# A change to a kernel

A Trainium2 kernel in raw Bass. Each change is traced through the code before it is run; then its result is given, and at the end why.

## The inputs

From the reference program:

~~~python
D_MODEL = 1024
BATCH = 1
SEQ = 256
DEPTH = 2
HEAD_DIM = 64
SB_HEADS = (3 * D_MODEL) // (8 * HEAD_DIM)
FOX_HEADS = (3 * D_MODEL) // (8 * HEAD_DIM)
SB_DIM = SB_HEADS * HEAD_DIM
FOX_DIM = FOX_HEADS * HEAD_DIM
POOL_WINDOWS = (2, 4, 8, 16)
POOL_DIM = D_MODEL // 4
POOL_GROUP = POOL_DIM // len(POOL_WINDOWS)
MIX_DIM = SB_DIM + FOX_DIM + POOL_DIM
SPLIT_POINTS = [SB_DIM, 2 * SB_DIM, 3 * SB_DIM,
                3 * SB_DIM + FOX_DIM, 3 * SB_DIM + 2 * FOX_DIM, 3 * SB_DIM + 3 * FOX_DIM,
                3 * SB_DIM + 3 * FOX_DIM + FOX_HEADS]
C_IN = 3 * SB_DIM + 3 * FOX_DIM + FOX_HEADS + POOL_DIM
Q_BLOCK = 128
MEM_LEN = 256
XA_HEADS = 4
XA_HEAD_DIM = D_MODEL // XA_HEADS
D_FF = ((8 * D_MODEL // 3 + 255) // 256) * 256
N_EXPERTS = 8
TOP_K = 2
MOE_BLOCK = 256
N_DENSE = (DEPTH + 1) // 2
N_MOE = DEPTH // 2
EPS = 1e-6
kernel_name = 'hymba_sb_fox_pool_moe_trunk'
_drawn_inputs = setup_inputs
def setup_inputs(seed: int = 0) -> dict:
    key = jax.random.key(seed)
    ks = jax.random.split(key, 26)
    f32 = jnp.float32
    def nrm(k, shape, fan_in):
        return jax.random.normal(k, shape, f32) * (fan_in ** -0.5)
    def gain(k, shape):
        return 1.0 + 0.05 * jax.random.normal(k, shape, f32)
    return {
        'x': jax.random.normal(ks[0], (BATCH, SEQ, D_MODEL), f32),
        'mem': jax.random.normal(ks[1], (BATCH, MEM_LEN, D_MODEL), f32),
        'mix_norm_pre': gain(ks[2], (DEPTH, D_MODEL)),
        'mix_norm_post': gain(ks[3], (DEPTH, D_MODEL)),
        'w_in': nrm(ks[4], (DEPTH, D_MODEL, C_IN), D_MODEL),
        'b_forget': 2.0 + 0.5 * jax.random.normal(ks[5], (DEPTH, FOX_HEADS), f32),
        'pool_w': nrm(ks[6], (DEPTH, len(POOL_WINDOWS), POOL_GROUP, POOL_GROUP), POOL_GROUP),
        'pool_scale': 1.0 + 0.1 * jax.random.normal(ks[7], (DEPTH, POOL_DIM), f32),
        'w_out': nrm(ks[8], (DEPTH, MIX_DIM, D_MODEL), MIX_DIM),
        'xa_norm_pre': gain(ks[9], (DEPTH, D_MODEL)),
        'xa_norm_post': gain(ks[10], (DEPTH, D_MODEL)),
        'mem_norm': gain(ks[11], (DEPTH, D_MODEL)),
        'xa_wq': nrm(ks[12], (DEPTH, D_MODEL, D_MODEL), D_MODEL),
        'xa_wkv': nrm(ks[13], (DEPTH, D_MODEL, 2 * D_MODEL), D_MODEL),
        'xa_wo': nrm(ks[14], (DEPTH, D_MODEL, D_MODEL), D_MODEL),
        'ffn_norm_pre': gain(ks[15], (DEPTH, D_MODEL)),
        'ffn_norm_post': gain(ks[16], (DEPTH, D_MODEL)),
        'dense_w_gate': nrm(ks[17], (N_DENSE, D_MODEL, D_FF), D_MODEL),
        'dense_w_up': nrm(ks[18], (N_DENSE, D_MODEL, D_FF), D_MODEL),
        'dense_w_down': nrm(ks[19], (N_DENSE, D_FF, D_MODEL), D_FF),
        'router_w': nrm(ks[20], (N_MOE, D_MODEL, N_EXPERTS), D_MODEL),
        'moe_w_gate': nrm(ks[21], (N_MOE, N_EXPERTS, D_MODEL, D_FF), D_MODEL),
        'moe_w_up': nrm(ks[22], (N_MOE, N_EXPERTS, D_MODEL, D_FF), D_MODEL),
        'moe_w_down': nrm(ks[23], (N_MOE, N_EXPERTS, D_FF, D_MODEL), D_FF),
    }
def setup_inputs(seed=0):
    import zlib
    import numpy as np
    out = dict(_drawn_inputs(seed))
    spreads = {}
    factors = {}
    for name, (base, spread) in spreads.items():
        noise = np.random.default_rng([zlib.crc32(name.encode()), seed]).standard_normal(out[name].shape)
        drawn = base * np.exp(spread * noise) if base else spread * noise
        out[name] = __import__('jax').numpy.asarray(drawn.astype(out[name].dtype))
    for name, factor in factors.items():
        out[name] = (out[name] * factor).astype(out[name].dtype)
    return out
~~~

## The kernel

This version passes the check below. Parts that the changes do not touch are left out, as marked.

~~~python
from contextlib import ExitStack, nullcontext
import numpy as np
import concourse.bass as bass
from concourse import mybir
ALU = mybir.AluOpType
ACT = mybir.ActivationFunctionType
AX_X = mybir.AxisListType.X
F32 = mybir.dt.float32
F32R = mybir.dt.float32r
I32 = mybir.dt.int32
U32 = mybir.dt.uint32
P = 128
D = 1024
SEQ = 256
DEPTH = 2
KT = D // P
TT = SEQ // P
HD = 64
HEADS = 6
# ... lines 20 to 23 left out
FF = 2816
FFC = 256
STEPS = FF // FFC
FPS = FFC // P
EXPERTS = 8
# ... lines 29 to 36 left out
SPLIT = 3
PIECE = KT * FFC
PIECE_DMAS = 2
NORMS = 7
PIECES = 30
MIXER = 3 * STEPS
HALF_BLOCK = P // 2
# ... lines 44 to 49 stand in the diff
TURNED_BEFORE = {("out", 6): "memT", ("xv", 2): "xaT"}
ORDER = [(name, i) for name, count in STAGES if name not in TURNED_BEFORE.values() for i in range(count)]
for _before, _name in TURNED_BEFORE.items():
    _at = ORDER.index(_before)
    ORDER[_at:_at] = [(_name, i) for i in range(COUNT[_name])]
SPLIT_STAGES = ("mixT", "pool", "memT", "xaT", "ffT")
# ... lines 56 to 68 left out
C_STRICT, C_MIN, C_CAUSAL = 640, 1024, 1408
C_IOTA, C_INV, C_EPS, C_TWICE, C_FOLD, C_END = 1792, 2048, 2560, 2561, 2689, 2817
# ... lines 71 to 92 left out
def build(nc, a, out, consts_dram):
    with ExitStack() as ctx:
        def sb(name, shape, dt=F32):
            return ctx.enter_context(nc.sbuf_tensor(name, shape, dt))
        def sem(name):
            return ctx.enter_context(nc.semaphore(name))
        banks = ctx.enter_context(nc.psum_tensor("banks", [P, BANKS, HALF], F32))
# ... lines 100 to 103 left out
        rows = sb("rows", [P, 2, 2 * KT * SEQ], F32R)
        res = sb("res", [P, TT, D])
        cst = sb("cst", [P, C_END])
# ... lines 107 to 121 left out
        eT_low = sb("eT_low", [P, GROUPS, SEQ], F32R)
        after_heads = sb("after_heads", [P, 4096])
# ... lines 124 to 135 left out
        def view(t, at, *dims):
            n = int(np.prod(dims))
            flat = t[:, at:at + n]
            if len(dims) == 1:
                return flat
            if len(dims) == 2:
                return flat.rearrange("p (a b) -> p a b", a=dims[0])
            return flat.rearrange("p (a b c) -> p a b c", a=dims[0], b=dims[1])
# ... lines 144 to 164 left out
        y_sb = view(after_heads, 0, 2, D)
        inner = view(after_heads, 2048, 2, WIDE)
        place_g = view(after_heads, 3072, TT, SEQ)
        spread = view(after_heads, 3584, 2, SEQ)
        gpre = after_heads[:, 0:D]
        xT = view(after_heads, D, KT, SEQ)
        eT_high = eT[:, :, :]
# ... lines 172 to 193 left out
        first = view(small, 80, TT, 8)
        second = view(small, 96, TT, 8)
        chosen = view(small, 112, TT, 8)
        gate = view(small, 144, TT, 8)
# ... lines 198 to 207 left out
        half_more = view(small, 320, 8)
# ... lines 209 to 217 left out
        low_ready = sem("low_ready")
# ... lines 219 to 241 left out
        mixed = sem("mixed")
        silu_ready = sem("silu_ready")
        hidden_ready = sem("hidden_ready")
        hidden_turned = sem("hidden_turned")
        hT_half, hT_ready = sem("hT_half"), sem("hT_ready")
        gpre_in, router_ready = sem("gpre_in"), sem("router_ready")
        row_gained, row_high, row_low = sem("row_gained"), sem("row_high"), sem("row_low")
        rows_out = sem("rows_out")
        gate_whole, up_whole = sem("gate_whole"), sem("up_whole")
        y_act, y_dve = sem("y_act"), sem("y_dve")
        logits_full = sem("logits_full")
# ... lines 253 to 258 stand in the diff
        sum_full, sum_added = sem("sum_full"), sem("sum_added")
        out_done = sem("out_done")
        def tile(layer, stage, i=0):
            return 1 + PER_LAYER * layer + ORDER.index((stage, i))
        def after(layer, stage):
            return tile(layer, stage, COUNT[stage] - 1) + 1
        def wait_moved(eng, n):
# ... lines 266 to 276 left out
        def wait_used(eng, layer, c, r):
            start = first_piece(layer)
            p = c - start - SPLIT
            if p < 0:
                if layer:
                    eng.wait_ge(mixed, layer * MIXER + p + 1)
# ... lines 283 to 286 left out
            if p >= PIECES or not isinstance(r, int) or r:
                eng.wait_ge(mixed, r * RAW + (c - SPLIT - before_mixer(layer) + 1))
        def weights(at, *dims):
            return view(w_high[:, at, :], 0, *dims), view(w_low[:, at, :], 0, *dims)
        def norm(layer, j):
            return NORMS * layer + (j + 1 if j else 0)
        def split_tile(layer, stage, i):
# ... lines 294 to 297 left out
            parts = []
            for j in range(2):
                d = 2 * i + j
                g = GAIN_OF[stage] + KT * layer + d
                high, low = (mix_high, mix_low) if stage == "xaT" else (x_high, x_low)
                parts.append((high[:, d, :], src[:, j * SEQ:(j + 1) * SEQ], gcols[:, g:g + 1], low[:, d, :]))
            return parts
        def plain_tile(move, layer, stage, i):
            src = banks[:, tile(layer, stage, i) % BANKS, 0:SEQ]
            cols = slice(i // 2 * FFC, (i // 2 + 1) * FFC)
# ... lines 308 to 323 left out
        def piece(e, kind, s, i=0):
            c = c_moe + MIXER * e
            if kind == "down":
                return c + (MIXER - 1 if s == WIDE_STEPS - 1 else 8 + 6 * s + i - (2 if s == WIDE_STEPS - 2 else 0))
            start = 4 + 6 * (s - 1) if s else 0
            return c + start + i + (of_step(s) if kind == "up" else 0)
        def of_step(s):
            return 2 if s < WIDE_STEPS - 1 else 1
        def width(s):
            return of_step(s) * FFC
        def wait_mixed(eng, c):
            eng.wait_ge(mixed, MIXER + (c - c_moe + 1))
        def step_at(e, s):
            return STEPS + WIDE_STEPS * e + s
        def pair_of(half, s):
            return 4 + 2 * ((half + s) % 2)
        def bank_of(half, s, b, blocks):
            return 4 + half if blocks == 1 else pair_of(half, s) + b
        def turned_of(s, blocks):
            if blocks == 1:
                return view(banks[:, 6, :], 0, GROUPS, P)[:, 0:2 * of_step(s), :]
            at = pair_of(0, s)
            both = banks[:, at:at + 2, :].rearrange("p a b -> p (a b)")
            return view(both, 0, GROUPS, SEQ)[:, 0:2 * of_step(s), :]
        def counts_of(eng):
            return [eng.value_load(count_i[0:1, e:e + 1], min_val=0, max_val=SEQ) for e in range(EXPERTS)]
# ... lines 350 to 356 stand in the diff
                    eng.br(f"{name}_class4_{e}")
                for groups in range(1, GROUPS + 1):
                    with nc.body(f"{name}_class{groups}_{e}", valid_engines=[eng.engine]):
# ... lines 360 to 365 stand in the diff
            return [(dst[:, j, :], banks[:, 2 * j:2 * j + 2, :].rearrange("p a b -> p (a b)")) for j in range(2)]
        turned_bank = view(banks[:, 6, :], 0, FPS, SEQ)
        def w(name, layer):
            return a[name][layer].rearrange("(k p) n -> p k n", p=P)
        counts = {}
        block = ctx.enter_context(nc.Block())
        @block.sync
        def _(sp):
            sp.dma_start(h_res[:, :, :], a["x"][0].rearrange("(t p) d -> p t d", p=P)).then_inc(x_in, 16)
            sp.dma_start(cst[:, :], consts_dram).then_inc(consts_in, 16)
# ... lines 376 to 393 left out
            def columns(c, src):
                dst = view(raw[:, c % RAW, :], 0, KT, FFC)
                half = KT // 2
# ... lines 397 to 414 left out
            def down(ws, c, r, at):
# ... lines 416 to 425 left out
            def wide_pieces(e, name, kind, s):
                src = a[name][0, e].rearrange("(k p) n -> p k n", p=P)
                at = slice(s * WIDE, s * WIDE + width(s))
                for i in range(of_step(s)):
                    c = piece(e, kind, s, i)
                    per = KT // of_step(s)
                    dst = view(raw[:, c % RAW, :], 0, per, width(s))
                    half = per // 2
# ... lines 434 to 466 left out
        def _(pool):
            steps = [0]
            def chain(ins):
                steps[0] += 1
                ins.then_inc(pool_step, 1)
                pool.wait_ge(pool_step, steps[0])
# ... lines 473 to 485 left out
            for layer in range(DEPTH):
# ... lines 487 to 495 left out
                for c in range(2):
# ... lines 497 to 506 left out
                    for half, src in enumerate((run_a, run_b)):
                        rows = slice(64 * half, 64 * half + 64)
# ... lines 509 to 523 left out
            def gated_places(e):
                pool.wait_ge(spread_full, e)
                for t in range(TT):
                    g = gate[:, t, e:e + 1]
                    wide = place_g[:, t, :].rearrange("p (b h s) -> p b h s", b=2, h=2)
                    slots = iota.rearrange("p (b h s) -> p b h s", b=2, h=2)
# ... lines 530 to 545 left out
        def _(act):
            steps = [0]
            def chain(ins):
                steps[0] += 1
                ins.then_inc(act_step, 1)
                act.wait_ge(act_step, steps[0])
            def move(out_, in_, scale=1.0):
                return act.activation(out_, in_, ACT.Copy, scale=scale)
# ... lines 554 to 609 left out
            def heads(layer):
                for i in range(HEADS + 2):
# ... lines 612 to 623 left out
                    if 1 <= i <= HEADS:
# ... lines 625 to 628 left out
                        move(fox_pT[:, j % 2, :], banks[:, 5, 0:TRI]).then_inc(fox_pt, 1)
                    if i >= 2 and i % 2 == 1:
                        pair = (i - 3) // 2
                        act.wait_ge(sb_out, HEADS * layer + 2 * pair + 2)
                        move(mix_high[:, pair, :], banks[:, 7, 0:SEQ]).then_inc(sb_high, 1)
                        act.wait_ge(fox_out, HEADS * layer + 2 * pair + 2)
                        move(mix_high[:, PAIRS + pair, :], banks[:, 6, 0:SEQ]).then_inc(fox_high, 1)
            def xa_heads(layer):
                for i in range(XH + 2):
                    if i < XH:
# ... lines 639 to 642 left out
                        for t in range(TT):
                            cols = slice(t * SEQ, t * SEQ + SEQ)
# ... lines 645 to 647 left out
                    if 1 <= i <= XH:
                        j, n = i - 1, XH * layer + i - 1
                        act.wait_ge(xa_turned, n + 1)
                        move(x_pT[:, j % 2, :], banks[:, 2 + j % 2, :]).then_inc(xa_pt, 1)
# ... lines 652 to 656 left out
            def turned(n, blocks):
                act.wait_ge(hidden_turned, n + 1)
                move(hT_high[:, :, 0:blocks * P], turned_bank[:, :, 0:blocks * P]).then_inc(hT_half, 1)
            def silu(c, r, n, blocks):
                act.wait_ge(mixed, r * RAW + (c + 1 - before_mixer(0)))
                act.activation(silu_g.rearrange("p b f -> p (b f)")[:, 0:blocks * FFC], banks[:, 4, 0:blocks * FFC],
                               ACT.Silu).then_inc(silu_ready, 1)
# ... lines 664 to 672 left out
            def take_output(layer, c, r, y, blocks):
                act.wait_ge(mixed, r * RAW + (c + 1 - before_mixer(layer)))
                move(*halves_of_output(y, blocks)[0]).then_inc(y_act, 1)
# ... lines 676 to 679 left out
                    for j in range(2):
                        step(layer, c + 5 + 3 * j, k, k * 2 + (2 + j), 2)
                step(layer, c + MIXER - 4, 0, STEPS - 1, 2)
                act.preload_act_table_set("natural_log_exp_and_others")
                take_output(layer, c + MIXER - 1, 0, y, 2)
            def take_gathered(e, tokens, columns, at):
# ... lines 686 to 692 stand in the diff
                with act.If(tokens < HALF_BLOCK + 1):
                    some(1)
                with act.Else():
                    some(GROUPS)
            def ahead(c):
                c += SPLIT
                if c < c_moe + MIXER * EXPERTS:
# ... lines 700 to 706 stand in the diff
                    if stacked:
                        wait_mixed(act, piece(e, kind, s, of_step(s) - 1))
                        move(low_rows[:, half, 0:width(s)],
                             banks[:, bank_of(half, s, blocks - 1, blocks), 0:width(s)]).then_inc(rows_out, 1)
                def take_silu(s):
                    if stacked:
                        act.wait_ge(gate_whole, WIDE_STEPS * e + s + 1)
                    else:
                        wait_mixed(act, piece(e, "gate", s, of_step(s) - 1))
                    at = bank_of(0, s, 0, blocks)
                    act.activation(inner[:, 0:blocks, 0:width(s)], banks[:, at:at + blocks, 0:width(s)],
                                   ACT.Silu).then_inc(silu_ready, 1)
                def take_turned(s):
                    act.wait_ge(hidden_turned, step_at(e, s) + 1)
                    src = turned_of(s, blocks)
                    move(eT_high[:, 0:2 * of_step(s), 0:blocks * P], src).then_inc(hT_half, 1)
                def take_spread(at):
                    act.wait_ge(spread_full, e + 1)
                    move(spread[:, 0:blocks, :].rearrange("p a b -> p (a b)"),
                         banks[:, at, 0:blocks * SEQ]).then_inc(spread_ready, 1)
# ... lines 727 to 729 left out
                if not stacked:
                    act.nop().then_inc(rows_out, 2 * WIDE_STEPS)
# ... lines 732 to 760 left out
                hint = act.mark_branch_hint_location()
# ... lines 762 to 766 left out
                wait_mixed(act, piece(e, "down", WIDE_STEPS - 1))
                move(*halves_of_output(y_sb, blocks)[0]).then_inc(y_act, 1)
# ... lines 769 to 771 left out
            for layer in range(DEPTH):
# ... lines 773 to 775 left out
                if layer == 0:
                    act.wait_ge(tile_full, 1)
                    move(gcols[:, :], banks[:, 0, 0:G_ROWS]).then_inc(tile_act, 1)
# ... lines 779 to 831 left out
        def _(dve):
            steps = [0]
            def chain(ins):
                steps[0] += 1
                ins.then_inc(dve_step, 1)
                dve.wait_ge(dve_step, steps[0])
# ... lines 838 to 855 left out
            def move(out_, in_, scale=1.0):
                return dve.tensor_scalar(out_, in_, scale, None, ALU.mult)
            def low(out_, in_, high, gain=None):
                if gain is None:
                    return dve.tensor_tensor(out_, in_, plain(high), ALU.subtract)
                return dve.scalar_tensor_tensor(out=out_, in0=in_, scalar=gain, in1=plain(high), op0=ALU.mult,
                                                op1=ALU.subtract)
# ... lines 863 to 904 left out
            def heads(layer):
                for i in range(HEADS + 2):
                    if i < HEADS:
# ... lines 908 to 920 left out
                        dve.tensor_tensor(sb_keep[:, i % 2, :], sb_keep[:, i % 2, :], strict, ALU.mult).then_inc(sb_kept, 1)
# ... lines 922 to 933 left out
                    if i >= 2 and i % 2 == 1:
                        pair = (i - 3) // 2
                        dve.wait_ge(sb_high, PAIRS * layer + pair + 1)
                        low(mix_low[:, pair, :], banks[:, 7, 0:SEQ], mix_high[:, pair, :]).then_inc(sb_mix, 1)
                        dve.wait_ge(fox_high, PAIRS * layer + pair + 1)
                        low(mix_low[:, PAIRS + pair, :], banks[:, 6, 0:SEQ], mix_high[:, PAIRS + pair, :]).then_inc(fox_mix, 1)
            def xa_heads(layer):
                for i in range(XH + 2):
                    if i < XH:
# ... lines 943 to 946 left out
                        dve.tensor_scalar(x_nmax[:, i % 2, :], x_max[:, i % 2, :], -1.0, None, ALU.mult).then_inc(xa_max, 1)
                        dve.wait_ge(xa_exp, n + 1)
                        chain(dve.reciprocal(x_inv[:, i % 2, :], x_sum[:, i % 2, :]))
                        for t in range(TT):
                            cols = slice(t * SEQ, t * SEQ + SEQ)
# ... lines 952 to 960 left out
            def product(c, r, n, blocks):
                dve.wait_ge(silu_ready, n + 1)
                dve.wait_ge(mixed, r * RAW + (c + 2 - before_mixer(0)))
                cols = slice(0, blocks * FFC)
                dve.tensor_tensor(hidden.rearrange("p b f -> p (b f)")[:, cols],
                                  silu_g.rearrange("p b f -> p (b f)")[:, cols],
                                  banks[:, 5, cols], ALU.mult).then_inc(hidden_ready, 1)
            def turned(n, blocks):
                dve.wait_ge(hT_half, n + 1)
                low(*(t[:, :, 0:blocks * P] for t in (hT_low, turned_bank, hT_high))).then_inc(hT_ready, 1)
# ... lines 971 to 979 left out
            def take_output(layer, c, r, y, blocks):
                dve.wait_ge(mixed, r * RAW + (c + 1 - before_mixer(layer)))
                move(*halves_of_output(y, blocks)[1]).then_inc(y_dve, 1)
            def find_places(e):
                for t in range(TT):
                    dve.tensor_scalar(place[:, t, :], iota, rank[:, t, e:e + 1], chosen[:, t, e:e + 1],
                                      ALU.is_equal, ALU.mult).then_inc(place_ready, 1)
# ... lines 987 to 994 left out
            def ahead(c):
                c += SPLIT
                if c < c_moe + MIXER * EXPERTS:
                    dve.wait_ge(high_ready, c + 1)
                    low(w_low[:, c % SPLIT, :], raw[:, c % RAW, :], w_high[:, c % SPLIT, :]).then_inc(low_ready, 1)
            def add_share(e, i):
                t, hh = i // 2, i % 2
# ... lines 1002 to 1008 stand in the diff
                    if stacked:
                        dve.wait_ge(up_whole, WIDE_STEPS * e + s + 1)
                    else:
                        wait_mixed(dve, piece(e, "up", s, of_step(s) - 1))
                    both, at = inner[:, 0:blocks, 0:width(s)], bank_of(1, s, 0, blocks)
                    dve.tensor_tensor(both, both, banks[:, at:at + blocks, 0:width(s)], ALU.mult).then_inc(hidden_ready, 1)
                def take_turned(s):
                    dve.wait_ge(hT_half, step_at(e, s) + 1)
                    src, parts = turned_of(s, blocks), slice(0, 2 * of_step(s))
                    for b in range(blocks):
# ... lines 1019 to 1022 left out
                        else:
                            cols = slice(b * P, (b + 1) * P)
                            ins = low(eT_low[:, parts, cols], src[:, :, cols], eT_high[:, parts, cols])
                    ins.then_inc(hT_ready, 1)
                for s in range(WIDE_STEPS):
# ... lines 1028 to 1035 left out
                    if e and s == 0:
                        add_share(e - 1, 0)
                        add_share(e - 1, 1)
                    if two:
                        ahead(piece(e, "up", s, 0))
                    if not two:
                        multiply(s)
                    ahead(piece(e, "up", s, of_step(s) - 1))
                    if e and s == 0:
                        add_share(e - 1, 2)
                        add_share(e - 1, 3)
                    if two:
# ... lines 1048 to 1053 stand in the diff
                ahead(piece(e, "down", WIDE_STEPS - 2, 0))
                if blocks == 2:
                    take_turned(WIDE_STEPS - 1)
                ahead(piece(e, "down", WIDE_STEPS - 2, 1))
                wait_mixed(dve, piece(e, "down", WIDE_STEPS - 1))
                move(*halves_of_output(y_sb, blocks)[1]).then_inc(y_dve, 1)
                ahead(piece(e, "down", WIDE_STEPS - 1))
                return hint
            def route():
                dve.wait_ge(logits_full, 1)
                chain(dve.tensor_copy(logits.rearrange("p a b -> p (a b)"), banks[:, 7, 0:TT * 8]))
                for t in range(TT):
# ... lines 1066 to 1070 left out
                    dve.tensor_tensor(chosen[:, t, :], first[:, t, :], second[:, t, :], ALU.add).then_inc(chosen_ready, 1)
# ... lines 1072 to 1075 left out
                chain(dve.tensor_tensor(gate2[:, :], egap[:, :], gate1[:, :], ALU.mult))
                for t in range(TT):
                    chain(dve.tensor_scalar(gate[:, t, :], first[:, t, :], gate1[:, t:t + 1], None, ALU.mult))
                    chain(dve.scalar_tensor_tensor(out=gate[:, t, :], in0=second[:, t, :], scalar=gate2[:, t:t + 1],
                                                   in1=gate[:, t, :], op0=ALU.mult, op1=ALU.add))
                dve.wait_ge(rank_full, 1)
                chain(dve.tensor_copy(rank, view(banks[:, 6, :], 0, TT, 8)))
                counts = banks[:, 6, TT * 8:TT * 8 + 8]
                counted = logits[:, 0, :]
                chain(dve.tensor_copy(counted, counts))
                dve.tensor_copy(count_i[:, :], counted).then_inc(rank_ready, 1)
# ... lines 1087 to 1093 stand in the diff
                        ins = dve.scalar_tensor_tensor(out=rank_twice[:, b, t, :], in0=shifted, scalar=float(HALF_BLOCK),
                                                       in1=rank[:, t, :], op0=ALU.mult, op1=ALU.add)
                ins.then_inc(rank_ready, 1)
            dve.wait_ge(consts_in, 16)
            for layer in range(DEPTH):
                pre(layer, 0)
                if layer:
                    split(layer - 1, first_piece(layer) - 1 + SPLIT)
# ... lines 1102 to 1146 left out
        def _(pe):
# ... lines 1148 to 1162 left out
            def parts(pair, *at):
# ... lines 1164 to 1176 left out
            def pieces(layer, stage, tokens=None, x=x_parts):
                for i in range(COUNT[stage]):
# ... lines 1179 to 1189 left out
                    cols = slice((i % 2) * P, (i % 2 + 1) * P)
                    for k in range(KT):
                        if tokens is None:
                            stay, move = parts(wt, every, k, cols), parts(x, every, k, every)
                        else:
                            stay, move = parts(tokens, every, k, cols), parts(wt, every, k, every)
                        ins = product(dst, stay, move, k == 0, k == KT - 1)
                    ins.then_inc(tile_full, 1)
            def heads(layer):
                wait_moved(pe, after(layer, "v"))
                pe.wait_ge(decay_ready, layer + 1)
                for i in range(HEADS + 2):
                    if i < HEADS:
                        rows, c, n = slice(HD * (i % 2), HD * (i % 2) + HD), i // 2, HEADS * layer + i
# ... lines 1204 to 1207 left out
                        for t, cols, keys in ((0, slice(0, P), P), (1, slice(P, TRI), SEQ)):
                            pe.matmul(b[:, cols], fq[:, t * P:(t + 1) * P], fk[:, 0:keys], start=(t == 0), stop=False,
                                      skip_group_check=True)
# ... lines 1211 to 1216 left out
                        pe.matmul(b[:, SEQ:TRI], sk[:, P:SEQ], sq[:, P:SEQ], start=False, stop=False,
                                  skip_group_check=True).then_inc(sb_scored, 1)
                    if 1 <= i <= HEADS:
# ... lines 1220 to 1225 left out
                        pe.matmul(b[:, SEQ:TRI], neg_tri, keep[:, SEQ:TRI], start=False, stop=True,
                                  skip_group_check=True).then_inc(sb_summed, 1)
# ... lines 1228 to 1233 left out
                    if i >= 2:
                        j, n = i - 2, HEADS * layer + i - 2
                        out_rows, pairs = slice(HD * (j % 2), HD * (j % 2) + HD), PAIRS * layer + j // 2
                        for kind, b, wt, ready, moved, done in ((0, 7, sb_w, sb_wt, sb_mix, sb_out),
# ... lines 1238 to 1244 left out
                            pe.matmul(o[:, P:SEQ], v1, wt[:, j % 2, SEQ:TRI], start=False, stop=True,
                                      skip_group_check=True).then_inc(done, 1)
                pe.wait_ge(sb_mix, PAIRS * (layer + 1))
                pe.wait_ge(fox_mix, PAIRS * (layer + 1))
            def xa_heads(layer):
                wait_moved(pe, after(layer, "xq"))
                for i in range(XH + 2):
                    if i < XH:
# ... lines 1253 to 1255 left out
                        for t in range(TT):
                            for k in range(2):
                                ins = pe.matmul(banks[:, i % 2, t * SEQ:(t + 1) * SEQ], xqT[:, 2 * i + k, t * P:(t + 1) * P],
                                                xkT[:, 2 * i + k, :], start=(t == 0 and k == 0), stop=(k == 1),
                                                skip_group_check=True)
# ... lines 1261 to 1284 left out
            def wait_parts(c):
                pe.wait_ge(high_ready, c + 1)
                pe.wait_ge(low_ready, c + 1)
            def gate_or_up(c, at, half, x=x_parts, turned=None):
# ... lines 1289 to 1297 left out
                ins.then_inc(mixed, 1)
            def turn_hidden(n):
                pe.wait_ge(hidden_ready, n + 1)
# ... lines 1301 to 1304 left out
                ins.then_inc(hidden_turned, 1)
            def down(c, at, n, begin=False):
                wait_parts(c)
                pe.wait_ge(hT_ready, n + 1)
# ... lines 1309 to 1316 left out
                ins.then_inc(mixed, 1)
# ... lines 1318 to 1322 left out
            def gather(e, columns, at):
                pe.wait_ge(place_ready, TT * (e + 1))
                for d in columns:
                    for h, part in enumerate((xn_high, xn_low)):
                        for t in range(TT):
                            ins = pe.matmul(banks[:, at(d), h * SEQ:(h + 1) * SEQ], part[:, t, d * P:(d + 1) * P],
                                            place[:, t, :], start=(t == 0), stop=(t == TT - 1))
                    ins.then_inc(gathered, 1)
            def share(e, halves):
                pe.wait_ge(spread_ready, e + 1)
                pe.wait_ge(y_act, e + 2)
                pe.wait_ge(y_dve, e + 2)
                def add(blocks):
                    for i in halves:
                        t, hh = i // 2, i % 2
                        for m in range(blocks):
                            ins = pe.matmul(banks[:, i, :], spread[:, m, t * P:(t + 1) * P],
                                            y_sb[:, m, hh * HALF:(hh + 1) * HALF], start=(m == 0), stop=(m == blocks - 1))
                        ins.then_inc(sum_full, 1)
                with pe.If(counts["pe"][e] < P + 1):
                    add(1)
                with pe.Else():
# ... lines 1345 to 1357 stand in the diff
                        c = piece(e, kind, s, i)
                        wait_parts(c)
                        wt = weights(c % SPLIT, per, width(s))
                        for b in range(blocks):
                            for k in range(per):
                                ins = product(banks[:, bank_of(half, s, b, blocks), 0:width(s)], rows_of(b, i * per + k),
                                              parts(wt, every, k, every), i == 0 and k == 0,
                                              i == of_step(s) - 1 and k == per - 1, stacked(b))
                        ins.then_inc(mixed, 1)
                def whole(half, s):
                    done = (gate_whole, up_whole)[half]
                    if not stacked(blocks - 1):
                        return pe.nop().then_inc(done, 1)
                    pe.wait_ge(rows_out, 2 * (WIDE_STEPS * e + s) + half + 1)
                    pe.matmul(banks[:, bank_of(half, s, blocks - 1, blocks), 0:width(s)], fold, low_rows[:, half, 0:width(s)],
                              start=False, stop=True, skip_group_check=True).then_inc(done, 1)
                def turn(s):
                    pe.wait_ge(hidden_ready, step_at(e, s) + 1)
# ... lines 1376 to 1380 left out
                    ins.then_inc(hidden_turned, 1)
                def outputs(s, of=None, parts_of=None):
                    of = range(blocks) if of is None else of
                    pe.wait_ge(hT_ready, step_at(e, s) + 1)
                    if s == 0:
                        pe.wait_ge(sum_added, 4 * e + 1)
                    for i in range(of_step(s)) if parts_of is None else parts_of:
                        c = piece(e, "down", s, i)
                        wait_parts(c)
                        wt = weights(c % SPLIT, FPS, D)
                        for b in of:
                            cols = slice(b * P, (b + 1) * P)
                            for hh in range(2):
                                for j in range(FPS):
                                    ins = product(banks[:, 2 * b + hh, :],
                                                  (eT_high[:, 2 * i + j, cols], eT_low[:, 2 * i + j, cols]),
                                                  parts(wt, every, j, slice(hh * HALF, (hh + 1) * HALF)),
                                                  s == 0 and i == 0 and j == 0, True, stacked(b))
                        if b == blocks - 1:
                            ins.then_inc(mixed, 1)
                def scatter(at):
                    pe.wait_ge(place_g_ready, TT * (e + 1))
                    for m in range(blocks):
                        for t in range(TT):
                            ins = pe.transpose(banks[:, at, m * SEQ + t * P:m * SEQ + (t + 1) * P],
                                               place_g[:, t, m * P:(m + 1) * P], ident)
                    ins.then_inc(spread_full, 1)
                def next_rows(pair, at):
                    if e + 1 < EXPERTS:
# ... lines 1410 to 1416 stand in the diff
                        hint = pe.mark_branch_hint_location()
                    if blocks == 1 and s:
                        pe.wait_ge(silu_ready, step_at(e, s))
                    columns("gate", 0, s)
                    if e and s == 0:
                        share(e - 1, (0, 1))
                    if s and blocks == 1:
                        turn(s - 1)
                    if s and blocks == 2:
                        pe.wait_ge(hT_ready, step_at(e, s))
# ... lines 1427 to 1445 left out
                    pe.wait_ge(silu_ready, step_at(e, s) + 1)
# ... lines 1447 to 1452 left out
                    if 1 <= s <= 4 and e + 1 < EXPERTS:
                        pe.wait_ge(x_ready, KT * (e + 1) + 2 * s)
                    if s == 5:
                        pe.wait_ge(spread_ready, e + 1)
# ... lines 1457 to 1547 left out
~~~

## The check

Each version is built for the chip and then run in the instruction-level simulator with its race detector on. The run must end, and the outputs must be finite and agree with the reference within bounds. A version can fail by a data race, a semaphore race, a deadlock, NaN or inf, wrong values, a read of memory that it has not written, or a refusal by the build. The simulator fills memory that was never written with NaN and refuses most reads of bytes that still belong to an earlier tile.

## Change 1, to the kernel above

~~~diff
--- before.py
+++ after.py
@@ -44,6 +44,9 @@
 WIDE = 2 * FFC
 WIDE_STEPS = 6
 GROUPS = 4
+WIDE_SLOTS = {3: P + P // 4, 4: SEQ}
+TAKEN = 2 * FF // P
+FILLED = TAKEN - 2 * WIDE_STEPS
 STAGES = [("mixT", 4), ("f", 1), ("u", 2), ("fqk", 6), ("sqk", 6), ("v", 6), ("pool", 2), ("out", 8),
           ("memT", 4), ("xk", 8), ("xv", 8), ("xaT", 4), ("xq", 8), ("xo", 8), ("ffT", 4)]
 COUNT = dict(STAGES)
@@ -253,6 +256,7 @@
         gap_ready, gap_exp = sem("gap_ready"), sem("gap_exp")
         chosen_ready = sem("chosen_ready")
         rank_full, rank_ready = sem("rank_full"), sem("rank_ready")
+        block_full, block_taken = sem("block_full"), sem("block_taken")
         place_ready, place_g_ready = sem("place_ready"), sem("place_g_ready")
         gathered, x_ready = sem("gathered"), sem("x_ready")
         spread_full, spread_ready = sem("spread_full"), sem("spread_ready")
@@ -350,7 +354,7 @@
         def experts(eng, name, counts, do):
             for e, tokens in enumerate(counts):
                 eng.br_cond(tokens < HALF_BLOCK + 1, f"{name}_class1_{e}", f"{name}_over1_{e}")
-                for groups, most in ((2, P), (3, P + HALF_BLOCK)):
+                for groups, most in ((2, P), (3, WIDE_SLOTS[3])):
                     with nc.body(f"{name}_over{groups - 1}_{e}", valid_engines=[eng.engine]):
                         eng.br_cond(tokens < most + 1, f"{name}_class{groups}_{e}", f"{name}_over{groups}_{e}")
                 with nc.body(f"{name}_over3_{e}", valid_engines=[eng.engine]):
@@ -360,6 +364,16 @@
                         ahead = do(e, groups)
                         eng.br(f"{name}_next{e}").branch_hint(ahead)
                 nc.switch_bb(f"{name}_next{e}")
+        def blocks_of(s):
+            return width(s) // P
+        def bank_wide(half, s, j):
+            return 4 + j + (half * blocks_of(s) if s == WIDE_STEPS - 1 else 0)
+        def taken_at(e, half, s, j):
+            return TAKEN * e + 2 * WIDE // P * s + half * blocks_of(s) + j + 1
+        def filled_at(e, half, s, j):
+            return FILLED * e + 2 * (WIDE // P - 1) * s + half * (blocks_of(s) - 1) + j + 1
+        sums_up = view(cst, C_STRICT, WIDE // P, SEQ)
+        silu_wide = view(after_heads, 2048, WIDE // P, SEQ)
         def halves_of_output(dst, blocks):
             if blocks == 1:
                 return [(dst[:, 0, j * HALF:(j + 1) * HALF], banks[:, j, :]) for j in range(2)]
@@ -686,7 +700,8 @@
                 def some(groups):
                     for d in columns:
                         act.wait_ge(gathered, KT * e + d + 1)
-                        dst = rows[:, e % 2, d * 2 * SEQ:(d + 1) * 2 * SEQ].rearrange("p (s h) -> p h s", h=2)
+                        dst = rows[:, e % 2, d * 2 * SEQ:(d + 1) * 2 * SEQ]
+                        dst = dst.rearrange("p (s h) -> p h s" if groups == 1 else "p (h s) -> p h s", h=2)
                         src = banks[:, at(d), :].rearrange("p (h s) -> p h s", h=2)
                         some_slots = slice(0, groups * HALF_BLOCK)
                         move(dst[:, :, some_slots], src[:, :, some_slots]).then_inc(x_ready, 1)
@@ -700,7 +715,43 @@
                     wait_mixed(act, c - SPLIT)
                     act.wait_ge(raw_in[c % RAW], (c // RAW + 1) * (16 * PIECE_DMAS))
                     move(w_high[:, c % SPLIT, :], raw[:, c % RAW, :]).then_inc(high_ready, 1)
+            def wide_expert(e, groups):
+                slots = slice(0, WIDE_SLOTS[groups])
+                following = counts["act"][e + 1] if e + 1 < EXPERTS else None
+                def take_silu(s):
+                    act.wait_ge(block_taken, taken_at(e, 0, s, blocks_of(s) - 1))
+                    whole = silu_wide[:, 0:blocks_of(s), slots]
+                    act.activation(whole, whole, ACT.Silu).then_inc(silu_ready, 1)
+                def take_hidden(s):
+                    act.wait_ge(hidden_ready, step_at(e, s) + 1)
+                    if s:
+                        wait_mixed(act, piece(e, "down", s - 1, 1 if of_step(s) == 2 else 0))
+                    parts = slice(0, blocks_of(s))
+                    move(eT_high[:, parts, slots], silu_wide[:, parts, slots]).then_inc(hT_half, 1)
+                act.nop().then_inc(rows_out, 2 * WIDE_STEPS)
+                for s in range(WIDE_STEPS):
+                    for i in range(of_step(s)):
+                        ahead(piece(e, "gate", s, i))
+                    take_silu(s)
+                    for i in range(of_step(s)):
+                        ahead(piece(e, "up", s, i))
+                    if s:
+                        ahead(piece(e, "down", s - 1, 0))
+                    take_hidden(s)
+                    if following is not None and 1 <= s <= 4:
+                        take_gathered(e + 1, following, (2 * s - 2, 2 * s - 1), lambda d: 6 + d % 2)
+                    if s:
+                        ahead(piece(e, "down", s - 1, 1))
+                hint = act.mark_branch_hint_location()
+                act.wait_ge(spread_full, e + 1)
+                move(spread.rearrange("p a b -> p (a b)"), banks[:, 4, :]).then_inc(spread_ready, 1)
+                wait_mixed(act, piece(e, "down", WIDE_STEPS - 1))
+                move(*halves_of_output(y_sb, 2)[0]).then_inc(y_act, 1)
+                ahead(piece(e, "down", WIDE_STEPS - 1))
+                return hint
             def expert(e, groups):
+                if groups > 2:
+                    return wide_expert(e, groups)
                 blocks, stacked = (groups + 1) // 2, groups % 2
                 following = counts["act"][e + 1] if e + 1 < EXPERTS else None
                 def low_half(kind, half, s):
@@ -1002,7 +1053,61 @@
                 dve.wait_ge(sum_full, e * 4 + (i + 1))
                 dst = res[:, t, hh * HALF:(hh + 1) * HALF]
                 dve.tensor_tensor(dst, banks[:, i, :], dst, ALU.add).then_inc(sum_added, 1)
+            def wide_expert(e, groups):
+                n = WIDE_SLOTS[groups]
+                slots = slice(0, n)
+                def sums(kind, half, s, dst):
+                    for j in range(blocks_of(s)):
+                        if j < blocks_of(s) - 1:
+                            dve.wait_ge(block_full, filled_at(e, half, s, j))
+                        else:
+                            wait_mixed(dve, piece(e, kind, s, of_step(s) - 1))
+                        at = bank_wide(half, s, j)
+                        dve.tensor_reduce(dst[:, j, slots], banks[:, at, 0:2 * n].rearrange("p (h s) -> p s h", h=2), AX_X,
+                                          ALU.add).then_inc(block_taken, 1)
+                def multiply(s):
+                    dve.wait_ge(silu_ready, step_at(e, s) + 1)
+                    dve.wait_ge(block_taken, taken_at(e, 1, s, blocks_of(s) - 1))
+                    whole = silu_wide[:, 0:blocks_of(s), slots]
+                    dve.tensor_tensor(whole, whole, sums_up[:, 0:blocks_of(s), slots], ALU.mult).then_inc(hidden_ready, 1)
+                def take_hidden(s):
+                    dve.wait_ge(hT_half, step_at(e, s) + 1)
+                    parts = slice(0, blocks_of(s))
+                    if groups == 4:
+                        low(eT_low[:, parts, slots], silu_wide[:, parts, slots], eT_high[:, parts, slots]).then_inc(hT_ready, 1)
+                        return
+                    first, rest = slice(0, P), slice(P, n)
+                    low(eT_low[:, parts, first], silu_wide[:, parts, first], eT_high[:, parts, first])
+                    low(eT_high[:, parts, P + HALF_BLOCK:n + HALF_BLOCK], silu_wide[:, parts, rest],
+                        eT_high[:, parts, rest]).then_inc(hT_ready, 1)
+                for s in range(WIDE_STEPS):
+                    dve.wait_ge(hT_ready, step_at(e, s))
+                    sums("gate", 0, s, silu_wide)
+                    for i in range(of_step(s)):
+                        ahead(piece(e, "gate", s, i))
+                    if e and s == 0:
+                        add_share(e - 1, 0)
+                        add_share(e - 1, 1)
+                    sums("up", 1, s, sums_up)
+                    multiply(s)
+                    for i in range(of_step(s)):
+                        ahead(piece(e, "up", s, i))
+                    if e and s == 0:
+                        add_share(e - 1, 2)
+                        add_share(e - 1, 3)
+                    if s:
+                        ahead(piece(e, "down", s - 1, 0))
+                    take_hidden(s)
+                    if s:
+                        ahead(piece(e, "down", s - 1, 1))
+                hint = dve.mark_branch_hint_location()
+                wait_mixed(dve, piece(e, "down", WIDE_STEPS - 1))
+                move(*halves_of_output(y_sb, 2)[1]).then_inc(y_dve, 1)
+                ahead(piece(e, "down", WIDE_STEPS - 1))
+                return hint
             def expert(e, groups):
+                if groups > 2:
+                    return wide_expert(e, groups)
                 blocks, stacked = (groups + 1) // 2, groups % 2
                 def multiply(s):
                     dve.wait_ge(silu_ready, step_at(e, s) + 1)
@@ -1048,6 +1153,7 @@
                         multiply(s)
                         for i in range(2 if s else 0):
                             ahead(piece(e, "down", s - 1, i))
+                dve.nop().then_inc(block_taken, TAKEN)
                 hint = dve.mark_branch_hint_location()
                 if blocks == 1:
                     take_turned(WIDE_STEPS - 1)
@@ -1087,7 +1193,7 @@
                 find_places(0)
                 chain(dve.tensor_scalar(up_to_half, counted, HALF_BLOCK + 0.5, None, ALU.is_lt))
                 chain(dve.tensor_scalar(past_half, counted, P + 0.5, None, ALU.is_gt))
-                chain(dve.tensor_scalar(half_more, counted, P + HALF_BLOCK + 0.5, None, ALU.is_lt))
+                chain(dve.tensor_scalar(half_more, counted, WIDE_SLOTS[3] + 0.5, None, ALU.is_lt))
                 chain(dve.tensor_tensor(past_half, past_half, half_more, ALU.mult))
                 for t in range(TT):
                     for b, shifted in enumerate((up_to_half, past_half)):
@@ -1345,13 +1451,14 @@
                     add(2)
             def expert(e, groups):
                 blocks = (groups + 1) // 2
-                paired = rows[:, e % 2, :].rearrange("p (k b s h) -> p k b s h", k=KT, b=2, h=2)
+                each = rows[:, e % 2, :].rearrange("p (k n) -> p k n", k=KT)
+                planes = rows[:, e % 2, :].rearrange("p (k h s) -> p k h s", k=KT, h=2)
                 def stacked(b):
                     return groups == 2 * b + 1
                 def rows_of(b, k):
                     if stacked(b):
-                        return (paired[:, k, b, 0:HALF_BLOCK, :],)
-                    return [paired[:, k, b, :, h] for h in range(2)]
+                        return (each[:, k, 0:P],)
+                    return [planes[:, k, h, b * P:(b + 1) * P] for h in range(2)]
                 def columns(kind, half, s):
                     per = KT // of_step(s)
                     for i in range(of_step(s)):
@@ -1410,7 +1517,58 @@
                         if blocks == 1 and pair[0]:
                             pe.wait_ge(x_ready, KT * (e + 1) + pair[0])
                         gather(e + 1, pair, at)
+                def wide_columns(kind, half, s):
+                    n = WIDE_SLOTS[groups]
+                    per = KT // of_step(s)
+                    for i in range(of_step(s)):
+                        c = piece(e, kind, s, i)
+                        wait_parts(c)
+                        w_h, w_l = weights(c % SPLIT, per, width(s))
+                        for j in range(blocks_of(s)):
+                            if i == 0:
+                                if half and of_step(s) == 2:
+                                    pe.wait_ge(block_taken, taken_at(e, 0, s, j))
+                                elif s:
+                                    pe.wait_ge(block_taken, taken_at(e, 1, s - 1, j + 2 * half))
+                                if e + 1 < EXPERTS and s > 1 and bank_wide(half, s, j) == 6:
+                                    pe.wait_ge(x_ready, KT * (e + 1) + 2 * (s - 1))
+                            dst, cols = banks[:, bank_wide(half, s, j), :], slice(j * P, (j + 1) * P)
+                            for k in range(per):
+                                x = planes[:, i * per + k, :, :]
+                                pe.matmul(dst[:, 0:2 * n].rearrange("p (h s) -> p h s", h=2), w_h[:, k, cols], x[:, :, 0:n],
+                                          start=(i == 0 and k == 0), stop=False, skip_group_check=True)
+                                ins = pe.matmul(dst[:, 0:SEQ], w_l[:, k, cols], x[:, 0, :], start=False,
+                                                stop=(i == of_step(s) - 1 and k == per - 1), skip_group_check=True)
+                            if i == of_step(s) - 1 and j < blocks_of(s) - 1:
+                                ins.then_inc(block_full, 1)
+                        ins.then_inc(mixed, 1)
+                def wide_expert():
+                    pe.nop().then_inc(gate_whole, WIDE_STEPS)
+                    pe.nop().then_inc(up_whole, WIDE_STEPS)
+                    pe.nop().then_inc(hidden_turned, WIDE_STEPS)
+                    for s in range(WIDE_STEPS):
+                        if s == WIDE_STEPS - 1:
+                            hint = pe.mark_branch_hint_location()
+                        wide_columns("gate", 0, s)
+                        if e and s == 0:
+                            share(e - 1, (0, 1))
+                        wide_columns("up", 1, s)
+                        if e and s == 0:
+                            share(e - 1, (2, 3))
+                        if s:
+                            outputs(s - 1)
+                        if e + 1 < EXPERTS and 1 <= s <= 4:
+                            pe.wait_ge(block_taken, taken_at(e, 1, s, blocks_of(s) - 1))
+                            gather(e + 1, (2 * s - 2, 2 * s - 1), lambda d: 6 + d % 2)
+                    pe.wait_ge(block_taken, taken_at(e, 0, WIDE_STEPS - 1, 0))
+                    scatter(4)
+                    outputs(WIDE_STEPS - 1)
+                    pe.wait_ge(spread_ready, e + 1)
+                    return hint
                 pe.wait_ge(x_ready, KT * (e + 1))
+                if groups > 2:
+                    return wide_expert()
+                pe.nop().then_inc(block_full, FILLED)
                 hint = None
                 for s in range(WIDE_STEPS):
                     if s == WIDE_STEPS - 1:
~~~

### Trace

1. Hunks in order.
- Constants: WIDE_SLOTS {3: 160, 4: 256}, TAKEN, FILLED.
- Semaphores `block_full` and `block_taken`.
- Class 3 ends at 160 instead of 192 in `experts`.
- Helpers, plus `sums_up` over `cst` and `silu_wide` over `after_heads`.
- ACT `take_gathered`: slots interleaved for class 1 only, otherwise two planes in `rows`.
- ACT `wide_expert` for classes 3 and 4 (banks 0, 1, 4, 6 and 7, `eT_high`, `spread`, `y_sb`).
- DVE `wide_expert`, and a `block_taken` nop in the old path.
- Route: `half_more` limit becomes 160.5.
- PE: `rows_of` views, `wide_columns`, `wide_expert`, and nops on `block_full`, `gate_whole`, `up_whole`, `hidden_turned`.

2. Counts. FF is 2816, so TAKEN = 44 and FILLED = 44 - 12 = 32. A wide expert has four blocks for s = 0..4 and two for s = 5. Reductions: 5*8 + 4 = 44. `block_full`: 5*6 + 2 = 32. `taken_at(e,1,5,1)` = 44e + 40 + 2 + 1 + 1 = 44e + 44, and `filled_at(e,1,5,0)` = 32e + 30 + 1 + 0 + 1 = 32e + 32. The old path adds exactly 32 and 44 by nop, so every class gives equal totals.

3. Can a nop's increment overtake an earlier real one, since the Trainium skill's PSUM page says a nop does not wait for earlier engine work? PE ends each expert with `outputs`, which waits for the last `hT_ready`. That follows the last reduction, which itself waited for `block_full` and `mixed`. `dve.nop()` for a later expert likewise follows DVE's `hT_ready` waits. The earlier increments have landed.

4. Layout of `rows`. Class 1 still writes `p (s h)`, and `each[:, k, 0:P]` is the same 64 interleaved pairs as before. Class 2 reads `planes[:, k, h, 0:128]`, and ACT writes `(h s)` for every class above 1. The branch at 65 tokens agrees with the class 1 limit.

5. Bank layout for n = 160. The first matmul covers columns 0:320 as two planes of 160. The second writes `dst[:, 0:SEQ]`, 256 columns. Do columns 160..255 corrupt the low plane? They receive `w_l` times x_high slots 160..255. `place` compares the full 256-slot iota with the ranks, at most 160 ranks exist, and `some(GROUPS)` moves all 256 slots, so these inputs are zero. The addition is harmless. `start` occurs once per bank, on a matmul covering 320 columns; later ones fall within them. For n = 256 the output is 512 columns, one bank.

6. Bank reuse. For s < 5 both halves use banks 4..7. Up j waits for `taken_at(e,0,s,j)`; gate of s+1 waits for `taken_at(e,1,s,j)`. At s = 5 gate uses 4 and 5, up uses 6 and 7, waiting for j + 2. Gathers use 6 and 7 after the last up reduction. The next use of bank 6 waits for x_ready 8(e+1) + 2(s-1), both moves: 2 at s = 2 and 8 at s = 5. Bank 7 comes later on the same queue. Scatter uses bank 4 after gate block 0 of s = 5 is read, and PE waits for `spread_ready` before leaving. At s = 0, the previous `outputs(5)`, `spread_ready` and `x_ready` waits cover banks 4..7.

7. Is the piece order deadlock-free? Relative numbers: step 0 has 0..3, step 1 has 4..9, step 5 has gate 28, up 29, down(4) 30 and 31, then down(5) 32. `ahead(c)` supplies c + 3. At s = 1 ACT needs `mixed` for piece 9 before `take_hidden`; 9 was supplied by `ahead(6)`. At s = 5 it needs only piece 30, because blocks 0 and 1 alone are overwritten and down(4,0) reads exactly those; piece 30 came from `ahead(27)`. DVE follows the same order and needs high parts ACT has made by then. No cycle appears.

8. `find_places(e + 1)` is not called in the printed wide DVE code, yet PE gathers for e + 1 there. Only the call for expert 0 is shown. Its other call may stand in the left-out DVE loop lines or in the left-out driver; the printed lines do not decide it, so no failure rests on it.

9. `silu_wide` is 2048..3071, clear of `place_g` at 3072. `sums_up` is 640..1663 of `cst`, over strict, min and part of causal; iota begins at 1792, and twice and fold lie past 2560. The printed use of `strict` is in heads, before routing. DVE's reductions wait for its own `hT_ready`, so ACT's and DVE's reads of `silu_wide` have ended. `multiply` waits for its own reduction's increment, as the Vector page requires for a same-engine read after write. Outputs are fp32, one PSUM input per reduction: legal operands.

10. Class 3 hidden rows. ACT writes `eT_high` slots 0:160; DVE writes low parts into 192:224 and into `eT_low` 0:128. `outputs` for b = 1 loads columns 128:256, so 160:192 and 224:256 are neither high nor low parts. `place_g` has zero columns there (halves of 64: 128 + s and 192 + s), so finite leftovers vanish in `share`. Could they be NaN? A class 1 or 2 expert writes only 0:128, so a first class 3 expert depends on what `eT` held before. The allocation and earlier uses of `eT` are left out; `eT_high = eT[:, :, :]` renames an existing tensor. This stays open and matters only if some expert has 129..160 tokens.

11. The route matches: duplicated ranks apply for 129..160 tokens, shifted by 64, which equals the 128 and 192 layout. At 161 or more, class 4 uses `eT_low` for both blocks.

12. Weighing: the counters, banks, pieces and layouts close. The riskiest new access is the matmul spill into columns 160:256, closed by zero slots from `some(GROUPS)`. The remaining danger is the unwritten gap in `eT_high`, followed by the unseen `find_places` call. Neither is established by printed lines, so a pass is forecast with limited confidence.

Verdict before the run: it passes the check (chance of passing: 60 in 100).

### Result

The version passed the check. It also gave the right result on a Trainium2 chip.

## Why change 1 passed

A near version failed with a data race:

~~~text
PsumBankConflict: PSUM bank conflict (core 0): PE WRITE(banks) and the earlier Activation READ(banks) both use PSUM bank 4, partitions 0-31, and nothing orders them: the earlier instruction is Activation instruction #492 and engine PE is only synchronized with Activation instructions through #490.
Prior Instruction I-2886 : ACT Activation wait:S[spread_full]>=1 out=[dt.float32@after_heads_set+3584:[[4096, 128], [1, 512]]] in=[dt.float32@banks_set+2048:[[4096, 128], [1, 512]], 0, 1, 0] func=ActivationFunctionType.Copy  update:S[spread_ready]++1
[cut]
~~~

From that version to this one:

~~~diff
--- before.py
+++ after.py
@@ -1564,4 +1564,5 @@
                     scatter(4)
                     outputs(WIDE_STEPS - 1)
+                    pe.wait_ge(spread_ready, e + 1)
                     return hint
                 pe.wait_ge(x_ready, KT * (e + 1))
~~~

Bank 4 is where this could most easily break. At the end of a wide expert PE fills it with `scatter(4)`, and ACT later reads all of it: `move(spread.rearrange("p a b -> p (a b)"), banks[:, 4, :]).then_inc(spread_ready, 1)`. The next expert's first gate columns write bank 4 again; in the wide path `bank_wide(0, 0, 0)` is 4. At s = 0 the gate call of `wide_columns` has no `block_taken` wait, and `x_ready` concerns the earlier gathers. `share` does wait on `spread_ready`, but only after those gate columns.

So `pe.wait_ge(spread_ready, e + 1)` before `return hint` is what orders the write behind the read. The near version lacks just this line. Its message names the ACT copy waiting on `spread_full`>=1 and updating `spread_ready`, which is expert 0's move, against a PE write in bank 4. PE was synchronized with ACT only through #490, and the copy is #492. The message does not print the PE instruction; it is likely expert 1's first gate matmul.

The rule comes from the message and the PSUM page of the Trainium skill: two engines using one bank and quadrant need an order between them. Elsewhere within a wide expert, the `block_taken` waits order the reuse of banks 4 to 7 behind DVE's reductions, and `x_ready` orders the gathers' banks.

The trace in hindsight. The forecast was right. Step 6 decided it: "PE waits for `spread_ready` before leaving" is the line the near version lacks. Step 3 reaches a true conclusion but gives an insufficient reason where the DVE nop "follows DVE's `hT_ready` waits": the last such wait printed in the wide DVE path, `step_at(e, 5)`, covers steps only through s = 4. The final reductions are covered by `multiply(5)`, which waits for `block_taken` 44e + 44. The recounts of 44 and 32, the piece numbers in step 7 and the 320 columns in step 5 hold.

Steps 8 and 10 rested on left-out lines. The pass shows that neither a missing `find_places` nor the gap in `eT_high` harms this run; whether an expert there had 129 to 160 tokens is not printed.

To carry over. When a change adds a new path whose tail lets ACT read a PSUM bank that the next iteration's first matmuls write, check for a PE wait before those matmuls that covers that read, as the one on the read's own semaphore does here; a wait placed later in the next iteration does not order them.
